# Rework of the last MLP chunk (plain column half interleaved with a seven-product half), the norm, SGU-load and token-scale schedule that follows from it, and the start-up instructions

A Trainium2 kernel in Tile, reviewed for correctness before it was run.

## The reference

~~~python
import jax, jax.numpy as jnp
from jax import lax
import numpy as np
D_MODEL = 2048
BATCH = 1
SEQ = 256
DEPTH = 2
CHUNK = 64
N_MIXERS = 2
N_HEADS = 16
HEAD_DIM = D_MODEL // N_HEADS
Q_BLOCK = 128
SGU_CHUNK = 128
SGU_WIDTH = D_MODEL
SGU_GROUPS = 16
SGU_GROUP_DIM = SGU_WIDTH // SGU_GROUPS
D_FF = 4 * D_MODEL
N_FOX = (DEPTH + 1) // 2
N_SGU = DEPTH // 2
EPS = 1e-6
NEG_INF = -1e30
kernel_name = "fox_gmlp_interleaved_hybrid"
def rmsnorm(x, g):
    xf = x.astype(jnp.float32)
    y = xf * lax.rsqrt(jnp.mean(xf * xf, axis=-1, keepdims=True) + EPS)
    return (y * g.astype(jnp.float32)).astype(x.dtype)
def forgetting_attention(h, w_in, b_f, g_q, g_k, w_out):
    B, S, _ = h.shape
    proj = h @ w_in
    q, k, v, f_logit = jnp.split(proj, [D_MODEL, 2 * D_MODEL, 3 * D_MODEL], axis=-1)
    q = q.reshape(B, S, N_HEADS, HEAD_DIM)
    k = k.reshape(B, S, N_HEADS, HEAD_DIM)
    v = v.reshape(B, S, N_HEADS, HEAD_DIM)
    q = rmsnorm(q, g_q).astype(jnp.float32) * (HEAD_DIM ** -0.5)
    k = rmsnorm(k, g_k).astype(jnp.float32)
    log_f = jax.nn.log_sigmoid((f_logit + b_f).astype(jnp.float32))
    c = jnp.cumsum(log_f, axis=1).transpose(0, 2, 1)
    outs = []
    for i in range(S // Q_BLOCK):
        q0 = i * Q_BLOCK
        kend = q0 + Q_BLOCK
        qb = q[:, q0:kend]
        kb = k[:, :kend]
        vb = v[:, :kend]
        s = jnp.einsum('bqhd,bkhd->bhqk', qb, kb)
        s = s + (c[:, :, q0:kend, None] - c[:, :, None, :kend])
        q_pos = q0 + jnp.arange(Q_BLOCK)
        k_pos = jnp.arange(kend)
        mask = k_pos[None, :] <= q_pos[:, None]
        s = jnp.where(mask[None, None], s, NEG_INF)
        p = jax.nn.softmax(s, axis=-1)
        outs.append(jnp.einsum('bhqk,bkhd->bqhd', p.astype(vb.dtype), vb))
    o = jnp.concatenate(outs, axis=1).reshape(B, S, D_MODEL)
    return o @ w_out
def spatial_gating(h, w_in, b_in, g_v, w_s, b_s, w_out):
    B, S, _ = h.shape
    uv = jax.nn.gelu(h @ w_in + b_in)
    u, v = jnp.split(uv, 2, axis=-1)
    n_chunks = S // SGU_CHUNK
    v = v.reshape(B, n_chunks, SGU_CHUNK, SGU_GROUPS, SGU_GROUP_DIM)
    v = rmsnorm(v, g_v)
    tril = jnp.tril(jnp.ones((SGU_CHUNK, SGU_CHUNK), dtype=bool))
    w_causal = jnp.where(tril[None], w_s, jnp.zeros_like(w_s))
    mixed = jnp.einsum('gts,bnsgd->bntgd', w_causal, v)
    mixed = mixed + b_s.T[None, None, :, :, None]
    gated = u * mixed.reshape(B, S, SGU_WIDTH)
    return gated @ w_out
def squared_relu_mlp(h, w1, w2):
    a = jax.nn.relu(h @ w1)
    return (a * a) @ w2
def setup_inputs(seed: int = 0) -> dict:
    key = jax.random.key(seed)
    ks = jax.random.split(key, 20)
    f32 = jnp.float32
    d_in = D_MODEL ** -0.5
    x = jax.random.normal(ks[0], (BATCH, SEQ, D_MODEL), f32)
    g_mix = 1.0 + 0.05 * jax.random.normal(ks[1], (DEPTH, D_MODEL), f32)
    g_mlp = 1.0 + 0.05 * jax.random.normal(ks[2], (DEPTH, D_MODEL), f32)
    fox_w_in = d_in * jax.random.normal(ks[3], (N_FOX, D_MODEL, 3 * D_MODEL + N_HEADS), f32)
    fox_b_f = jnp.linspace(2.0, 6.0, N_HEADS, dtype=f32)[None, :] + 0.1 * jax.random.normal(ks[4], (N_FOX, N_HEADS), f32)
    fox_g_q = 1.0 + 0.05 * jax.random.normal(ks[5], (N_FOX, HEAD_DIM), f32)
    fox_g_k = 1.0 + 0.05 * jax.random.normal(ks[6], (N_FOX, HEAD_DIM), f32)
    fox_w_out = d_in * jax.random.normal(ks[7], (N_FOX, D_MODEL, D_MODEL), f32)
    sgu_w_in = d_in * jax.random.normal(ks[8], (N_SGU, D_MODEL, 2 * SGU_WIDTH), f32)
    sgu_b_in = 0.02 * jax.random.normal(ks[9], (N_SGU, 2 * SGU_WIDTH), f32)
    sgu_g_v = 1.0 + 0.05 * jax.random.normal(ks[10], (N_SGU, SGU_GROUPS, SGU_GROUP_DIM), f32)
    sgu_w_s = 0.5 * SGU_CHUNK ** -0.5 * jax.random.normal(ks[11], (N_SGU, SGU_GROUPS, SGU_CHUNK, SGU_CHUNK), f32)
    sgu_b_s = 1.0 + 0.1 * jax.random.normal(ks[12], (N_SGU, SGU_GROUPS, SGU_CHUNK), f32)
    sgu_w_out = SGU_WIDTH ** -0.5 * jax.random.normal(ks[13], (N_SGU, SGU_WIDTH, D_MODEL), f32)
    mlp_w1 = d_in * jax.random.normal(ks[14], (DEPTH, D_MODEL, D_FF), f32)
    mlp_w2 = 0.5 * D_FF ** -0.5 * jax.random.normal(ks[15], (DEPTH, D_FF, D_MODEL), f32)
    return {"x": x, "g_mix": g_mix, "g_mlp": g_mlp,
            "fox_w_in": fox_w_in, "fox_b_f": fox_b_f, "fox_g_q": fox_g_q, "fox_g_k": fox_g_k, "fox_w_out": fox_w_out,
            "sgu_w_in": sgu_w_in, "sgu_b_in": sgu_b_in, "sgu_g_v": sgu_g_v, "sgu_w_s": sgu_w_s, "sgu_b_s": sgu_b_s, "sgu_w_out": sgu_w_out,
            "mlp_w1": mlp_w1, "mlp_w2": mlp_w2}
def reference(x, g_mix, g_mlp, fox_w_in, fox_b_f, fox_g_q, fox_g_k, fox_w_out,
              sgu_w_in, sgu_b_in, sgu_g_v, sgu_w_s, sgu_b_s, sgu_w_out, mlp_w1, mlp_w2):
    for i in range(DEPTH):
        h = rmsnorm(x, g_mix[i])
        j = i // N_MIXERS
        if i % N_MIXERS == 0:
            x = x + forgetting_attention(h, fox_w_in[j], fox_b_f[j], fox_g_q[j], fox_g_k[j], fox_w_out[j])
        else:
            x = x + spatial_gating(h, sgu_w_in[j], sgu_b_in[j], sgu_g_v[j], sgu_w_s[j], sgu_b_s[j], sgu_w_out[j])
        h = rmsnorm(x, g_mlp[i])
        x = x + squared_relu_mlp(h, mlp_w1[i], mlp_w2[i])
    return x
_drawn_inputs = setup_inputs
def setup_inputs(seed=0):
    import zlib
    import numpy as np
    out = dict(_drawn_inputs(seed))
    spreads = {}
    factors = {'fox_g_q': 3.941, 'fox_g_k': 4.481, 'sgu_b_in': 5.017, 'sgu_g_v': 6.966}
    for name, (base, spread) in spreads.items():
        noise = np.random.default_rng([zlib.crc32(name.encode()), seed]).standard_normal(out[name].shape)
        drawn = base * np.exp(spread * noise) if base else spread * noise
        out[name] = __import__('jax').numpy.asarray(drawn.astype(out[name].dtype))
    for name, factor in factors.items():
        out[name] = (out[name] * factor).astype(out[name].dtype)
    return out
~~~

## The kernel before

This version passed the check below.

Parts that the change does not touch are left out, as marked.

~~~python
from contextlib import ExitStack
import concourse.bass as bass
import concourse.tile as tile
from concourse import mybir
from concourse.masks import make_identity
F32 = mybir.dt.float32
F32R = mybir.dt.float32r
AF = mybir.ActivationFunctionType
ALU = mybir.AluOpType
AX = mybir.AxisListType
P = 128
D = 2048
S = 256
NT = S // P
KB = D // P
HEADS = 16
HD = D // HEADS
DFF = 4 * D
NSL = 512
GH = 4
EPS = 1e-6
NEG_INF = -1e30
C_GMIX0, C_GMLP0, C_GMIX1, C_GMLP1 = 0, 16, 32, 48
C_GQ, C_GK, C_GV, C_BU, C_BF = 64, 65, 66, 82, 98
N_PAR = 114
HALF = 1024
STAGE_BUFS = 4
SPLIT_BUFS = 4
SPLIT_AHEAD = 3
LOAD_AHEAD = SPLIT_AHEAD + STAGE_BUFS - 1
MC = 8
UNITS = (2, 2, 2, 2, 2, 2, 2, 0)
class Build:
    def __init__(self, tc, ins, out):
        self.tc, self.nc, self.ins, self.out = tc, tc.nc, ins, out
        self.halves = []
        self.steps = []
        self.sums = {}
        self.quads = {}
        self.tasks = {}
        self.split = {}
        self.staged = {}
    def load(self, i):
        if i >= len(self.halves) or i in self.staged or callable(self.halves[i]):
            return
        st = self.p_stage.tile([P, HALF], F32, name="w_stage")
        self.staged[i] = st
# ... lines 48 to 50 left out
    def sum_up(self, i):
        for fn in self.sums.get(i, ()):
            fn()
    def split_hi(self, i):
        if i >= len(self.halves):
            return
        if callable(self.halves[i]):
            self.staged[i] = self.halves[i]()
        hi = self.p_split.tile([P, HALF], F32R, name="w_hi", bufs=SPLIT_BUFS + 1)
        self.split[i] = [hi, None]
        for sl in self.pieces(i):
            self.nc.scalar.copy(out=hi[:, sl], in_=self.staged[i][:, sl])
    def split_lo(self, i):
        if i >= len(self.halves):
            return
        st, hi = self.staged[i], self.split[i][0]
        lo = self.split[i][1] = self.p_split.tile([P, HALF], F32R, name="w_lo")
        for sl in self.pieces(i):
            self.nc.vector.tensor_tensor(out=lo[:, sl], in0=st[:, sl], in1=hi[:, sl].bitcast(F32), op=ALU.subtract)
    def pieces(self, i):
        n = 2 if i < 2 else 1
        w = HALF // n
        return [slice(j * w, (j + 1) * w) for j in range(n)]
    def at(self, step, fn):
        self.tasks.setdefault(step, []).append(fn)
    def unit_x(self, chunks, opnd, done, by_token=False):
        nc = self.nc
        acc = []
        for c, src in enumerate(chunks):
            for h in range(2):
                i = len(self.halves)
                self.halves.append(src[:, h * HALF:(h + 1) * HALF])
                def work(i=i, k0=c * 4 + h * 2):
                    if not acc:
                        acc.extend(self.acc() for _ in range(NT))
                    hi, lo = self.split[i]
                    o = getattr(self, opnd)
                    order = [(k, t) for k in range(2) for t in range(NT)]
                    if by_token and k0 == KB - 2:
                        order.sort(key=lambda kt: kt[1])
                    for k, t in order:
                        kb = k0 + k
                        ws = slice(k * NSL, (k + 1) * NSL)
                        xh = o[:, kb, 0, t * P:(t + 1) * P]
                        xl = o[:, kb, 1, t * P:(t + 1) * P]
                        nc.tensor.matmul(out=acc[t], lhsT=xh, rhs=hi[:, ws], start=(kb == 0), stop=False)
                        nc.tensor.matmul(out=acc[t], lhsT=xh, rhs=lo[:, ws], start=False, stop=False)
                        nc.tensor.matmul(out=acc[t], lhsT=xl, rhs=hi[:, ws], start=False, stop=(kb == KB - 1))
                self.steps.append(work)
        last = len(self.steps) - 1
        self.at(last, lambda: done(acc, last))
        return last
    def mm_w(self, i, acc, kb, opnd):
        nc = self.nc
# ... lines 105 to 107 left out
        nc.tensor.matmul(out=acc, lhsT=hi[:, ws], rhs=o[:, kb, :, :].rearrange("p a s -> p (a s)"),
                         start=(kb == 0), stop=False)
        nc.tensor.matmul(out=acc[:, 0:S], lhsT=lo[:, ws], rhs=o[:, kb, 0, :], start=False, stop=(kb == KB - 1))
    def chunk_w(self, src, opnd, done):
# ... lines 112 to 124 left out
    def acc(self):
        return self.p_acc.tile([P, NSL], F32, name="acc")
    def aux(self):
        return self.p_aux.tile([P, NSL], F32, name="aux")
    def rsqrt(self, ss, n, inv, name):
        nc = self.nc
        v = self.small.tile([P, n], F32, name=name + "_v")
        r = self.small.tile([P, n], F32, name=name)
# ... lines 133 to 135 left out
    def square_sum(self, ss, t, n):
        junk = self.tmp.tile([P, 2, S], F32, name="m_a").rearrange("p a s -> p (a s)")
        self.nc.scalar.activation(out=junk, in_=self.x[:, t, n * NSL:(n + 1) * NSL], func=AF.Square,
                                  accum_out=ss[:, t, n:n + 1])
    def total_rsqrt(self, ss, key):
        tot = self.small.tile([P, NT], F32, name="tot_" + key)
        self.nc.vector.tensor_reduce(out=tot, in_=ss, axis=AX.X, op=ALU.add)
        self.r[key] = self.rsqrt(tot, NT, 1.0 / D, "r_" + key)
    def h_init(self, i):
        for k in (2 * i, 2 * i + 1):
            self.put_scaled(self.xT[:, k * S:(k + 1) * S], C_GMIX0, k)
    def put_scaled(self, src, gcol, kb):
        nc = self.nc
        g = self.par[:, gcol + kb:gcol + kb + 1]
# ... lines 150 to 152 left out
    def put_parts(self, src, hi, lo):
        nc = self.nc
        nc.scalar.copy(out=hi, in_=src)
        nc.vector.tensor_tensor(out=lo, in0=src, in1=hi.bitcast(F32), op=ALU.subtract)
    def residual(self, n, acc, scale, out=False):
        nc = self.nc
        for t in range(NT):
# ... lines 160 to 170 left out
    def next_norm(self, n, step, gcol, key):
        nc = self.nc
        if n == 0:
            self.ss[key] = self.small.tile([P, NT, 4], F32, name="ss_" + key)
# ... lines 175 to 217 left out
    def alloc_a(self):
        self.A = self.p_a.tile([P, KB, 2, S], F32R, name="A")
    def x_norm(self):
        nc = self.nc
        ss = self.small.tile([P, NT, 4], F32, name="ss_mix0")
# ... lines 223 to 230 left out
    def fox_f(self):
        nc = self.nc
        wf = self.att.tile([P, GH, S + P], F32, name="scores").rearrange("p h s -> p (h s)")
        wf = wf[:, 0:KB * HEADS].rearrange("p (k h) -> p k h", h=HEADS)
        nc.sync.dma_start(out=wf, in_=self.ins["fox_f"].rearrange("p (k h) -> p k h", h=HEADS))
        f = self.att.tile([P, KB, 2, HEADS], F32R, name="f_parts")
        sel = self.small.tile([2 * HEADS, HEADS], F32, name="sel")
        z = self.att.tile([P, GH, S + P], F32, name="probsT").rearrange("p h s -> p (h s)")[0:2 * HEADS, 0:2 * S]
# ... lines 239 to 258 left out
    def fox_f_gate(self):
        nc = self.nc
        n = NT * HEADS
        T = lambda name: self.small.tile([P, n], F32, name=name)
# ... lines 263 to 278 left out
    def fox_c(self):
# ... lines 280 to 286 left out
        self.c = self.small.tile([P, NT * HEADS], F32, name="c_tok")
# ... lines 288 to 291 left out
        nct = self.att.tile([P, GH, P], F32, name="tt0").rearrange("p h s -> p (h s)")[0:HEADS, 0:S]
        nc.vector.tensor_scalar(out=nct, in0=pt[0:HEADS, 0:S], scalar1=-1.0, scalar2=None, op0=ALU.mult)
        nc.gpsimd.dma_start(out=self.c_dram, in_=nct)
    def fox_bias(self, g):
        nc = self.nc
        self.cb = self.att.tile([P, GH, S], F32, name="cb")
        rows = self.c_dram[g * GH:(g + 1) * GH, :].rearrange("h s -> (h s)").unsqueeze(0)
        nc.gpsimd.dma_start(out=self.cb.rearrange("p h s -> p (h s)"), in_=rows.broadcast_to([P, GH * S]))
    def fox_mask(self):
        nc, cb = self.nc, self.cb
        t0 = self.t0 = self.att.tile([P, GH, P], F32, name="tt0")
# ... lines 303 to 305 left out
    def fox_qk(self, g, w, acc, step):
# ... lines 307 to 309 left out
        q = self.att.tile([P, NT * GH, HD], F32, name="qk_nat")
        sq = self.att.tile([P, NT * GH, HD], F32, name="qk_sq")
# ... lines 312 to 315 left out
        ss = self.small.tile([P, NT * GH], F32, name="ss_qk")
        nc.vector.tensor_reduce(out=ss, in_=sq, axis=AX.X, op=ALU.add)
        r = self.rsqrt(ss, NT * GH, 1.0 / HD, "r_qk")
        qT = self.att.tile([P, GH, S], F32, name=nm + "T")
# ... lines 320 to 339 left out
    def fox_v(self, g, acc, step):
        r0 = self.r["mix0"]
        self.v = self.att.tile([P, NT, GH * HD], F32, name="v_nat")
        for t in range(NT):
            self.nc.scalar.activation(out=self.v[:, t, :], in_=acc[t], func=AF.Copy, scale=r0[:, t:t + 1])
    def fox_scores(self, g, hp):
        nc = self.nc
        if hp == 0:
            self.s = self.att.tile([P, GH, S + P], F32, name="scores")
# ... lines 349 to 363 left out
    def fox_softmax(self, g):
        nc, s = self.nc, self.s
        parts = (slice(0, P), slice(P, P + S))
        nmax = self.small.tile([P, 2, GH], F32, name="nmax")
        den = self.small.tile([P, 2, GH], F32, name="den")
        rden = self.small.tile([P, 2, GH], F32, name="rden")
# ... lines 370 to 381 left out
    def fox_pT(self, g, hp):
        nc = self.nc
        if hp == 0:
            self.pT = self.att.tile([P, GH, S + P], F32, name="probsT")
# ... lines 386 to 391 left out
    def fox_av(self, g, hp):
        nc = self.nc
        ps = self.aux()
        for j in range(2):
            h = 2 * hp + j
            nc.tensor.matmul(out=ps[:, j * S:(j + 1) * S], lhsT=self.v[:, 0, h * HD:(h + 1) * HD],
                             rhs=self.pT[:, h, 0:S], start=True, stop=False)
            nc.tensor.matmul(out=ps[:, j * S + P:(j + 1) * S], lhsT=self.v[:, 1, h * HD:(h + 1) * HD],
                             rhs=self.pT[:, h, S:S + P], start=False, stop=True)
        kb = g * GH + 2 * hp
        src = ps.rearrange("p (h s) -> p h s", s=S)
        self.put_parts(src, self.A[:, kb:kb + 2, 0, :], self.A[:, kb:kb + 2, 1, :])
    def out_proj(self, name, gcol, key):
        for n in range(4):
            def done(acc, step, n=n):
                self.residual(n, acc, None)
                tr = self.next_norm(n, step, gcol, key)
                self.at(step + (2 if n < 3 else 1), tr)
            self.unit_x([self.ins[name][n * 4 + c] for c in range(4)], "A", done)
    def pair_w3(self, srcs, done, late=False):
        nc = self.nc
        i = len(self.halves)
        acc = []
        index = {}
        def run(parts, new):
            for c, h in new:
                index[c, h] = len(self.halves)
                self.halves.append(srcs[c][:, h * HALF:(h + 1) * HALF])
            def work():
                if not acc:
                    if late:
                        acc.extend(self.acc()[:, 0:S] for _ in range(2))
                    else:
                        bank = self.acc()
                        acc.extend((bank[:, 0:S], bank[:, S:2 * S], bank))
                for c, a, b in parts:
                    for kb in range(a, b):
                        hi, lo = self.split[index[c, kb // 8]]
                        ws = slice((kb % 8) * P, (kb % 8 + 1) * P)
                        xh, xl = self.H[:, kb, 0, :], self.H[:, kb, 1, :]
                        nc.tensor.matmul(out=acc[c], lhsT=hi[:, ws], rhs=xh, start=(kb == 0), stop=False)
                        nc.tensor.matmul(out=acc[c], lhsT=hi[:, ws], rhs=xl, start=False, stop=False)
                        nc.tensor.matmul(out=acc[c], lhsT=lo[:, ws], rhs=xh, start=False, stop=(kb == KB - 1))
            self.steps.append(work)
        if late:
            run([(0, 0, 8)], [(0, 0)])
            yield
            run([(0, 8, 12), (1, 0, 4)], [(0, 1)])
            yield
            run([(1, 4, 12)], [(1, 0)])
            yield
            run([(0, 12, 16), (1, 12, 16)], [(1, 1)])
        else:
            for c in range(2):
                for h in range(2):
                    run([(c, 8 * h, 8 * h + 8)], [(c, h)])
                    if (c, h) != (1, 1):
                        yield
        self.at(len(self.steps) - 1, lambda: done(acc))
        yield
    def relu2(self, c, p):
        nc = self.nc
        rb2 = self.rb.unsqueeze(1).broadcast_to([P, 2, S])
        def done(acc):
            a = self.tmp.tile([P, 2, S], F32, name="m_a")
            if len(acc) == 3:
                nc.vector.scalar_tensor_tensor(out=a, in0=acc[2].rearrange("p (b s) -> p b s", s=S), scalar=0.0, in1=rb2,
                                               op0=ALU.max, op1=ALU.mult)
            else:
                for j in range(2):
                    nc.vector.scalar_tensor_tensor(out=a[:, j, :], in0=acc[j], scalar=0.0, in1=self.rb,
                                                   op0=ALU.max, op1=ALU.mult)
            nc.scalar.activation(out=a, in_=a, func=AF.Square)
            o = self.A[:, 8 * (c % 2):8 * (c % 2) + 8, :, :].rearrange("p (q k) a s -> p q k a s", q=2)[:, :, p, :, :]
            nc.scalar.copy(out=o[:, :, 0, :], in_=a)
            self.at(self.now + 1, lambda: self.quarters(c, p, a, o))
        return done
    def quarters(self, c, p, a, o):
        nc = self.nc
        nc.vector.tensor_tensor(out=o[:, :, 1, :], in0=a, in1=o[:, :, 0, :].bitcast(F32), op=ALU.subtract)
        if not (self.by_sums(c, 0) or self.by_sums(c, 1)):
            return
        s = self.sp.tile([P, 4, P], F32, name="sums")
        a11, a21, a12, a22 = a[:, 0, 0:P], a[:, 0, P:S], a[:, 1, 0:P], a[:, 1, P:S]
        nc.vector.tensor_tensor(out=s[:, 0], in0=a22, in1=a21, op=ALU.subtract)
        nc.vector.scalar_tensor_tensor(out=s[:, 1], in0=s[:, 0], scalar=-1.0, in1=a11, op0=ALU.mult, op1=ALU.subtract)
        nc.vector.tensor_tensor(out=s[:, 2], in0=a11, in1=a21, op=ALU.subtract)
        nc.vector.tensor_tensor(out=s[:, 3], in0=a12, in1=s[:, 1], op=ALU.add)
        d = self.SC[:, c % 2, p, :, :, :]
        nc.scalar.copy(out=d[:, :, 0, :], in_=s)
        self.at(self.now + 1, lambda: nc.vector.tensor_tensor(out=d[:, :, 1, :], in0=s, in1=d[:, :, 0, :].bitcast(F32),
                                                              op=ALU.subtract))
    def token_r(self, key):
        nc = self.nc
        r = self.r[key]
        dg = self.tmp.tile([P, 2, S], F32, name="m_a")[:, 0, :]
        for t in range(NT):
            nc.vector.tensor_scalar(out=dg[:, t * P:(t + 1) * P], in0=self.ident, scalar1=r[:, t:t + 1], scalar2=None,
                                    op0=ALU.mult)
        ps = self.aux()
        nc.tensor.matmul(out=ps[:, 0:S], lhsT=self.UO[:, P:2 * P], rhs=dg, start=True, stop=True)
        nc.scalar.copy(out=self.rb, in_=ps[:, 0:S])
    def add_x(self, t, n, bank, op=ALU.add, out=False):
        for a in range(0, NSL, NSL // 2 if out == 2 else NSL):
            w = NSL // 2 if out == 2 else NSL
            xs = self.x[:, t, n * NSL + a:n * NSL + a + w]
            self.nc.vector.tensor_tensor(out=xs, in0=xs, in1=bank[:, a:a + w], op=op)
            if out:
                self.nc.sync.dma_start(out=self.out[t * P:(t + 1) * P, n * NSL + a:n * NSL + a + w], in_=xs)
    def w2_quad(self, l, c, n, q):
        return self.ins["w2"][((l * MC + c) // 2 * 4 + n) * 4 + c % 2 * 2 + q]
    def sum_unit(self, l, c, u, out):
        nc = self.nc
        n0, n1 = 2 * u, 2 * u + 1
        bank, quad = {}, {}
        first, last = {}, {}
        def blk(q, t):
            def get(k):
                b = 8 * (c % 2) + 4 * q + k
                return self.A[:, b, 0, t * P:(t + 1) * P], self.A[:, b, 1, t * P:(t + 1) * P]
            return get
        def summed(n):
            return lambda k: (self.SC[:, c % 2, k, n, 0, :], self.SC[:, c % 2, k, n, 1, :])
        plan = (("p1", "Q", 0, "b11", blk(0, 0), ((0, n0, ALU.add),)),
                ("p3", "C12", 0, "b22", summed(3), ((0, n1, ALU.add),)),
                ("p2", "C11", 0, "b21", blk(1, 0), ((0, n0, ALU.add),)),
                ("p6", "Q", 1, "b22", summed(1), ((1, n0, ALU.add),)),
                ("p7", "R", 0, "b11", summed(2), ((1, n1, ALU.subtract),)),
                ("p5", "Q", 2, "b12", summed(0), ((0, n1, ALU.subtract), (1, n1, ALU.subtract))),
                ("p4", "R", 1, "b21", blk(1, 1), ((1, n0, ALU.add),)))
        ends = ((0, n0, "C11"), (0, n1, "Q"), (1, n0, "R"), (1, n1, "Q"))
        for name, bname, before, b, x, adds in plan:
            for j in range(2):
                i = len(self.halves)
                self.halves.append(lambda b=b, j=j: quad[b][:, j * HALF:(j + 1) * HALF])
                def work(i=i, j=j, bname=bname, before=before, x=x):
                    if bname not in bank:
                        bank[bname] = self.aux() if bname in "QR" else self.acc()
                    hi, lo = self.split[i]
                    for k in range(2):
                        xh, xl = x(2 * j + k)
                        ws = slice(k * NSL, (k + 1) * NSL)
                        for m, (s, w) in enumerate(((xh, hi), (xh, lo), (xl, hi))):
                            nc.tensor.matmul(out=bank[bname], lhsT=s, rhs=w[:, ws], start=(before == j == k == m == 0),
                                             stop=(j == k == 1 and m == 2), skip_group_check=True)
                self.steps.append(work)
                step = len(self.steps) - 1
                first.setdefault(name, step)
                last[name] = step
                if j == 1:
                    for t, n, op in adds:
                        self.at(step + 1, lambda t=t, n=n, op=op, bname=bname: self.add_x(
                            t, n, bank[bname], op, out and (t, n, bname) in ends))
                yield
        def load(b, n, q):
            t = quad[b] = self.sp.tile([P, 2 * HALF], F32, name=b)
            nc.sync.dma_start(out=t, in_=self.w2_quad(l, c, n, q))
        ahead = dict(b11=9, b22=9, b21=9, b12=13)
        for b, n, q, use, free in (("b11", n0, 0, "p1", "p7"), ("b22", n1, 1, "p3", "p6"), ("b21", n0, 1, "p2", "p4"),
                                   ("b12", n1, 0, "p2", "p5")):
            step = max(first[use] - SPLIT_AHEAD - ahead[b], self.free.get(b, 0), 0)
            self.quads.setdefault(step, []).append(lambda b=b, n=n, q=q: load(b, n, q))
            self.free[b] = last[free] - SPLIT_AHEAD + 1
            if b == "b12":
                self.quads.setdefault(step + 3, []).append(lambda: nc.gpsimd.dma_start(
                    out=quad["b12"], in_=self.w2_quad(l, c, n0, 0), accum_op=ALU.add))
        def sums(o, x, y, op):
            return lambda: nc.vector.tensor_tensor(out=quad[o], in0=quad[x], in1=quad[y], op=op)
        def dma_sum(o, x):
            return lambda: nc.gpsimd.dma_start(out=quad[o], in_=quad[x], accum_op=ALU.add)
        t2 = first["p6"] - 1
        self.sums.setdefault(t2, []).append(sums("b22", "b22", "b12", ALU.add))
        self.sums.setdefault(first["p7"] - 1, []).append(sums("b11", "b22", "b11", ALU.subtract))
        self.sums.setdefault(t2 + 2, []).append(dma_sum("b21", "b22"))
        assert t2 > last["p3"] and t2 + 1 > last["p2"] and first["p7"] - 1 > last["p1"]
    def plain_unit(self, l, c, u, out, ended):
        nc = self.nc
        for n in (2 * u, 2 * u + 1):
            acc = []
            for q in range(2):
                for h in range(2):
                    i = len(self.halves)
                    self.halves.append(self.w2_quad(l, c, n, q)[:, h * HALF:(h + 1) * HALF])
                    def work(i=i, q=q, h=h, acc=acc, n=n):
                        if not acc:
                            acc.extend(self.acc() for _ in range(NT))
                        hi, lo = self.split[i]
                        order = [(k, t) for k in range(2) for t in range(NT)]
                        if out and n == 3 and q == h == 1:
                            order.sort(key=lambda kt: kt[1])
                        for k, t in order:
                            b = 8 * (c % 2) + 4 * q + 2 * h + k
                            xh, xl = (self.A[:, b, a, t * P:(t + 1) * P] for a in range(2))
                            ws = slice(k * NSL, (k + 1) * NSL)
                            for m, (s, w) in enumerate(((xh, hi), (xh, lo), (xl, hi))):
                                nc.tensor.matmul(out=acc[t], lhsT=s, rhs=w[:, ws], start=(q == h == k == m == 0),
                                                 stop=(q == h == k == 1 and m == 2))
                    self.steps.append(work)
                    if (q, h) == (1, 1):
                        step = len(self.steps) - 1
                        def done(acc=acc, n=n, step=step):
                            for t in range(NT):
                                self.add_x(t, n, acc[t], out=out and (2 if n == 3 else 1))
                            if ended:
                                ended(n, step)
                        self.at(step, done)
                    yield
    def by_sums(self, c, u):
        return UNITS[c] > u
    def second(self, l, c, out, ended):
        for u in range(2):
            if self.by_sums(c, u):
                yield from self.sum_unit(l, c, u, out)
            else:
                yield from self.plain_unit(l, c, u, out, ended)
    def first(self, l, c):
        for p in range(4):
            b = (l * MC + c) * 8 + p
            yield from self.pair_w3([self.ins["w1"][b], self.ins["w1"][b + 4]], self.relu2(c, p), late=c == p == 0)
    @staticmethod
    def merge(a, na, b, nb):
        i = j = 0
        while i < na or j < nb:
            if j >= nb or (i < na and i * nb <= j * na):
                next(a)
                i += 1
            else:
                next(b)
                j += 1
        for g in (a, b):
            assert next(g, None) is None
    def mlp(self, l, key, gcol, nkey):
        s0 = len(self.steps)
        self.free = dict.fromkeys(("b11", "b12", "b21", "b22"), s0 + 1)
        def begin():
            self.end_mix()
            self.sp = self.mix()
            self.SC = self.sp.tile([P, 2, 4, 4, 2, P], F32R, name="SC")
        self.at(s0, begin)
        self.at(s0 + 2, lambda: self.token_r(key))
        def ended(n, step):
            self.at(step + 2, self.next_norm(n, step, gcol, nkey))
        for _ in self.first(l, 0):
            pass
        for c in range(MC):
            n2 = sum(14 if self.by_sums(c, u) else 8 for u in range(2))
            end = c == MC - 1
            g2 = self.second(l, c, end and nkey is None, ended if end and nkey is not None else None)
            if c < MC - 1:
                self.merge(self.first(l, c + 1), 16, g2, n2)
                continue
            for j in range(n2):
                next(g2)
            assert next(g2, None) is None
            e = len(self.steps) - 1
            if self.by_sums(c, 0) and nkey is not None:
                for n in range(2):
                    self.at(e - 5 + n, lambda n=n, e=e: self.at(e - 3 + n, self.next_norm(n, 0, gcol, nkey)))
    def sgu(self):
        nc, ins = self.nc, self.ins
        s0 = len(self.steps)
        self.at(s0 - 11, self.sgu_load)
        for n in range(4):
            self.unit_x([ins["sgu_v"][n * 4 + c] for c in range(4)], "H",
                        lambda acc, step, n=n: self.sgu_v(n, acc, step))
        self.at(s0 + 14, lambda: self.token_r("mix1"))
        for kb in range(16):
            self.chunk_w(ins["sgu_u"][kb], "H", lambda acc, step, kb=kb: self.sgu_u(kb, acc, step))
        self.out_proj("sgu_out", C_GMLP1, "mlp1")
    def sgu_load(self):
        nc = self.nc
        self.end_mix()
        self.sg = self.mix()
        self.wsT = self.sg.tile([P, 16, P], F32, name="wsT")
        nc.sync.dma_start(out=self.wsT, in_=self.ins["sgu_ws"])
        self.mixT = self.sg.tile([P, 16, S], F32, name="mixT")
        nc.vector.tensor_tensor(out=self.wsT, in0=self.wsT,
                                in1=self.UO[:, 0:P].unsqueeze(1).broadcast_to([P, 16, P]), op=ALU.mult)
    def sgu_v(self, n, acc, step):
        nc = self.nc
        r = self.r["mix1"]
        bv = self.sg.tile([P, NSL], F32, name="bv")
        bs = self.sg.tile([P, 4, P], F32, name="bs")
        nc.scalar.dma_start(out=bv, in_=self.ins["sgu_bv"][n])
        nc.scalar.dma_start(out=bs, in_=self.ins["sgu_bs"][n])
        v = self.sg.tile([P, NT, 4, HD], F32, name="v_sg")
        sq = self.sg.tile([P, NT, 4, HD], F32, name="v_sq")
        for t in range(NT):
            vt = v[:, t].rearrange("p g d -> p (g d)")
            nc.vector.scalar_tensor_tensor(out=vt, in0=acc[t], scalar=r[:, t:t + 1], in1=bv, op0=ALU.mult,
                                           op1=ALU.add)
            nc.scalar.activation(out=vt, in_=vt, func=AF.Gelu_apprx_tanh)
        ss = self.small.tile([P, NT * 4], F32, name="ss_v")
        v8, sq8 = v.rearrange("p t g d -> p (t g) d"), sq.rearrange("p t g d -> p (t g) d")
        def norm1():
            nc.vector.tensor_tensor(out=sq8, in0=v8, in1=v8, op=ALU.mult)
            nc.vector.tensor_reduce(out=ss, in_=sq8, axis=AX.X, op=ALU.add)
            self.rv = self.rsqrt(ss, NT * 4, 1.0 / HD, "r_v")
        def norm2():
            nc.vector.tensor_tensor(out=sq8, in0=v8, in1=self.rv.unsqueeze(2).broadcast_to([P, NT * 4, HD]),
                                    op=ALU.mult)
        def mix():
            for gp in range(2):
                ps = self.aux()
                for j in range(2):
                    g = 2 * gp + j
                    for t in range(NT):
                        nc.tensor.matmul(out=ps[:, j * S + t * P:j * S + (t + 1) * P], lhsT=sq[:, t, g, :],
                                         rhs=self.wsT[:, 4 * n + g, :], start=True, stop=True)
                for j in range(2):
                    g = 2 * gp + j
                    gv = self.par[:, C_GV + 4 * n + g:C_GV + 4 * n + g + 1]
                    nc.vector.scalar_tensor_tensor(
                        out=self.mixT[:, 4 * n + g, :].rearrange("p (t s) -> p t s", t=NT),
                        in0=ps[:, j * S:(j + 1) * S].rearrange("p (t s) -> p t s", t=NT), scalar=gv,
                        in1=bs[:, g, :].unsqueeze(1).broadcast_to([P, NT, P]), op0=ALU.mult, op1=ALU.add)
        self.at(step + 1, norm1)
        self.at(step + 3, norm2)
        self.at(step + 5, mix)
    def sgu_u(self, kb, acc, step):
        nc = self.nc
        part = self.tmp.tile([P, 2, S], F32, name="m_a")[:, 0, :]
        a = self.sg.tile([P, S], F32, name="u_a", bufs=3)
        nc.scalar.copy(out=part, in_=acc[:, S:2 * S])
        nc.vector.tensor_tensor(out=a, in0=acc[:, 0:S], in1=part, op=ALU.add)
        nc.vector.tensor_tensor(out=a, in0=a, in1=self.rb, op=ALU.mult)
        def gelu():
            nc.scalar.activation(out=a, in_=a, func=AF.Gelu_apprx_tanh, bias=self.par[:, C_BU + kb:C_BU + kb + 1])
        def gate():
            nc.vector.tensor_tensor(out=a, in0=a, in1=self.mixT[:, kb, :], op=ALU.mult)
        def parts():
            self.put_parts(a, self.A[:, kb, 0, :], self.A[:, kb, 1, :])
# ... lines 724 to 726 left out
    def run(self):
        tc, nc, ins = self.tc, self.nc, self.ins
        with ExitStack() as ctx:
            pool = lambda name, bufs, **kw: ctx.enter_context(tc.tile_pool(name=name, bufs=bufs, **kw))
# ... lines 731 to 740 left out
            self.mix = lambda: mix.enter_context(tc.tile_pool(name="mix", bufs=1))
# ... lines 742 to 744 left out
            self.H = const.tile([P, KB, 2, S], F32R, name="H")
            self.x = const.tile([P, NT, D], F32, name="x_res")
            self.par = const.tile([P, N_PAR], F32, name="par")
            self.c_dram = dram.tile([HEADS, S], F32, name="c_dram")
            self.ident = const.tile([P, P], F32, name="ident")
            self.tri = const.tile([P, P], F32, name="tri")
            self.UO = const.tile([P, 2 * P], F32, name="UO")
            self.mhalf = const.tile([P, 8], F32, name="mhalf")
            self.gq = const.tile([P, 1], F32, name="gq")
            self.rb = const.tile([P, S], F32, name="rb")
            self.fox()
            self.out_proj("fox_out", C_GMLP0, "mlp0")
            self.mlp(0, "mlp0", C_GMIX1, "mix1")
            self.sgu()
            self.mlp(1, "mlp1", None, None)
            staged = [i for i, src in enumerate(self.halves) if not callable(src)]
            self.loads = {}
            for m, i in enumerate(staged):
                if m >= LOAD_AHEAD:
                    self.loads.setdefault(staged[m - STAGE_BUFS] - SPLIT_AHEAD + 1, []).append(i)
            with tc.manual_schedule():
                nc.gpsimd.dma_start(out=self.par, in_=ins["par"])
                xT = self.xT = self.p_a.tile([P, 2 * KB * S], F32, name="A")
                for i in range(KB // 2):
                    sl = slice(2 * i * S, 2 * (i + 1) * S)
                    nc.sync.dma_start(out=xT[:, sl], in_=ins["xT"][:, sl])
                    if i < STAGE_BUFS:
                        self.load(i)
                nc.gpsimd.memset(self.UO, 1.0)
                nc.gpsimd.memset(self.mhalf, -0.5)
                nc.scalar.copy(out=self.gq, in_=self.mhalf[:, 0:1])
                warm = self.aux()
                for i in range(4):
                    nc.tensor.matmul(out=warm[:, 0:2 * P], lhsT=self.UO[:, 0:P], rhs=self.UO, start=True, stop=True)
                make_identity(nc, self.ident)
                nc.gpsimd.memset(self.tri, 0.0)
                nc.gpsimd.affine_select(out=self.tri, in_=self.tri, compare_op=ALU.is_ge, fill=NEG_INF, base=0,
                                        pattern=[[-1, P]], channel_multiplier=1)
                nc.gpsimd.affine_select(out=self.UO[:, 0:P], in_=self.UO[:, 0:P], compare_op=ALU.is_ge, fill=0.0,
                                        base=0, pattern=[[1, P]], channel_multiplier=-1)
                for i in range(STAGE_BUFS, LOAD_AHEAD):
                    self.load(i)
                for i in range(SPLIT_AHEAD):
                    self.h_init(i)
                    self.split_hi(i)
                    self.split_lo(i)
                nc.vector.tensor_scalar(out=self.gq, in0=self.par[:, C_GQ:C_GQ + 1], scalar1=float(HD) ** -0.5,
                                        scalar2=None, op0=ALU.mult)
                self.split_hi(SPLIT_AHEAD)
                i = 0
                while i < len(self.steps) or any(s >= i for s in self.tasks):
                    self.now = i
                    for fn in self.quads.get(i, ()):
                        fn()
                    for j in self.loads.get(i, ()):
                        self.load(j)
                    if i + SPLIT_AHEAD < KB // 2:
# ... lines 802 to 804 left out
                    self.split_hi(i + SPLIT_AHEAD + 1)
                    if i < len(self.steps):
                        self.steps[i]()
                    for fn in self.tasks.get(i, ()):
                        fn()
                    i += 1
def _x_chunks(w):
    n = w.shape[1] // NSL
    v = w.reshape(4, 4, P, n, NSL).transpose(3, 0, 2, 1, 4)
    return v.reshape(n * 4, P, 4 * NSL)
def _w_chunks(w):
    n = w.shape[1] // P
    return w.reshape(KB, P, n, P).transpose(2, 1, 0, 3).reshape(n, P, KB * P)
def _lay_out(i):
    import numpy as np
    cols = lambda a: np.reshape(a, (-1, P)).T
    wi = i["fox_w_in"][0]
    qkv = wi[:, :3 * D].reshape(D, 3, 4, NSL).transpose(0, 2, 1, 3).reshape(D, 3 * D)
    sw, sb = i["sgu_w_in"][0], i["sgu_b_in"][0]
    par = [cols(i["g_mix"][0]), cols(i["g_mlp"][0]), cols(i["g_mix"][1]), cols(i["g_mlp"][1]),
           cols(i["fox_g_q"][0]), cols(i["fox_g_k"][0]), cols(i["sgu_g_v"][0]), cols(sb[:D]),
           np.broadcast_to(i["fox_b_f"][0], (P, HEADS))]
    x = i["x"][0]
    a = {
        "x": x.reshape(NT, P, D).transpose(1, 0, 2).reshape(P, NT * D),
        "xT": x.T.reshape(KB, P, S).transpose(1, 0, 2).reshape(P, KB * S),
        "par": np.concatenate(par, axis=1),
        "fox_in": _x_chunks(qkv),
        "fox_f": wi[:, 3 * D:].reshape(KB, P, HEADS).transpose(1, 0, 2).reshape(P, KB * HEADS),
# ... lines 834 to 839 left out
        "sgu_ws": i["sgu_w_s"][0].transpose(2, 0, 1),
        "sgu_bv": np.broadcast_to(sb[D:].reshape(4, 1, NSL), (4, P, NSL)),
        "sgu_bs": np.broadcast_to(i["sgu_b_s"][0].reshape(4, 1, 4, P), (4, P, 4, P)),
    }
    return {k: np.ascontiguousarray(v) for k, v in a.items()}
def kernel(**inputs):
    import numpy as np
    import concourse.bacc as bacc
    from concourse.bass_utils import run_bass_kernel_spmd
    laid = _lay_out({k: np.asarray(v) for k, v in inputs.items()})
    nc = bacc.Bacc("TRN2", target_bir_lowering=False, num_devices=1)
    arrays, ins = {}, {}
    for name, a in laid.items():
        arrays[f"in_{name}"] = a
        ins[name] = nc.dram_tensor(f"in_{name}", a.shape, mybir.dt.from_np(a.dtype), kind="ExternalInput").ap()
    out = nc.dram_tensor("out_0", (S, D), F32, kind="ExternalOutput").ap()
# ... lines 856 to 860 left out
~~~

## The change

The last feed-forward chunk used to run entirely as plain products. It now runs columns n=0,1 plainly and n=2,3 with the seven-product scheme, with the steps of the two merged so that one covers the other's latency. The `UNITS` table and its helpers go away, and the next norm, `sgu_load` and the `wsT` masking move later to suit. At start-up the parameter load moves to the scalar queue and two memsets move to the vector engine, taking them off GpSimd.

~~~diff
--- before.py
+++ after.py
@@ -1,5 +1,6 @@
 from contextlib import ExitStack
+from itertools import chain, islice
 import concourse.bass as bass
 import concourse.tile as tile
 from concourse import mybir
 from concourse.masks import make_identity
@@ -28,9 +29,8 @@
 SPLIT_BUFS = 4
 SPLIT_AHEAD = 3
 LOAD_AHEAD = SPLIT_AHEAD + STAGE_BUFS - 1
 MC = 8
-UNITS = (2, 2, 2, 2, 2, 2, 2, 0)
 class Build:
     def __init__(self, tc, ins, out):
         self.tc, self.nc, self.ins, self.out = tc, tc.nc, ins, out
         self.halves = []
@@ -468,10 +468,8 @@
         return done
     def quarters(self, c, p, a, o):
         nc = self.nc
         nc.vector.tensor_tensor(out=o[:, :, 1, :], in0=a, in1=o[:, :, 0, :].bitcast(F32), op=ALU.subtract)
-        if not (self.by_sums(c, 0) or self.by_sums(c, 1)):
-            return
         s = self.sp.tile([P, 4, P], F32, name="sums")
         a11, a21, a12, a22 = a[:, 0, 0:P], a[:, 0, P:S], a[:, 1, 0:P], a[:, 1, P:S]
         nc.vector.tensor_tensor(out=s[:, 0], in0=a22, in1=a21, op=ALU.subtract)
         nc.vector.scalar_tensor_tensor(out=s[:, 1], in0=s[:, 0], scalar=-1.0, in1=a11, op0=ALU.mult, op1=ALU.subtract)
@@ -518,9 +516,9 @@
                 ("p6", "Q", 1, "b22", summed(1), ((1, n0, ALU.add),)),
                 ("p7", "R", 0, "b11", summed(2), ((1, n1, ALU.subtract),)),
                 ("p5", "Q", 2, "b12", summed(0), ((0, n1, ALU.subtract), (1, n1, ALU.subtract))),
                 ("p4", "R", 1, "b21", blk(1, 1), ((1, n0, ALU.add),)))
-        ends = ((0, n0, "C11"), (0, n1, "Q"), (1, n0, "R"), (1, n1, "Q"))
+        ends = {(0, n0, "C11"): 1, (0, n1, "Q"): 1, (1, n0, "R"): 2, (1, n1, "Q"): 1}
         for name, bname, before, b, x, adds in plan:
             for j in range(2):
                 i = len(self.halves)
                 self.halves.append(lambda b=b, j=j: quad[b][:, j * HALF:(j + 1) * HALF])
@@ -540,9 +538,9 @@
                 last[name] = step
                 if j == 1:
                     for t, n, op in adds:
                         self.at(step + 1, lambda t=t, n=n, op=op, bname=bname: self.add_x(
-                            t, n, bank[bname], op, out and (t, n, bname) in ends))
+                            t, n, bank[bname], op, out and ends.get((t, n, bname), 0)))
                 yield
         def load(b, n, q):
             t = quad[b] = self.sp.tile([P, 2 * HALF], F32, name=b)
             nc.sync.dma_start(out=t, in_=self.w2_quad(l, c, n, q))
@@ -576,10 +574,8 @@
                         if not acc:
                             acc.extend(self.acc() for _ in range(NT))
                         hi, lo = self.split[i]
                         order = [(k, t) for k in range(2) for t in range(NT)]
-                        if out and n == 3 and q == h == 1:
-                            order.sort(key=lambda kt: kt[1])
                         for k, t in order:
                             b = 8 * (c % 2) + 4 * q + 2 * h + k
                             xh, xl = (self.A[:, b, a, t * P:(t + 1) * P] for a in range(2))
                             ws = slice(k * NSL, (k + 1) * NSL)
@@ -590,21 +586,13 @@
                     if (q, h) == (1, 1):
                         step = len(self.steps) - 1
                         def done(acc=acc, n=n, step=step):
                             for t in range(NT):
-                                self.add_x(t, n, acc[t], out=out and (2 if n == 3 else 1))
+                                self.add_x(t, n, acc[t], out=out)
                             if ended:
                                 ended(n, step)
                         self.at(step, done)
                     yield
-    def by_sums(self, c, u):
-        return UNITS[c] > u
-    def second(self, l, c, out, ended):
-        for u in range(2):
-            if self.by_sums(c, u):
-                yield from self.sum_unit(l, c, u, out)
-            else:
-                yield from self.plain_unit(l, c, u, out, ended)
     def first(self, l, c):
         for p in range(4):
             b = (l * MC + c) * 8 + p
             yield from self.pair_w3([self.ins["w1"][b], self.ins["w1"][b + 4]], self.relu2(c, p), late=c == p == 0)
@@ -627,31 +615,28 @@
             self.end_mix()
             self.sp = self.mix()
             self.SC = self.sp.tile([P, 2, 4, 4, 2, P], F32R, name="SC")
         self.at(s0, begin)
-        self.at(s0 + 2, lambda: self.token_r(key))
+        self.at(s0 + 3, lambda: self.token_r(key))
         def ended(n, step):
             self.at(step + 2, self.next_norm(n, step, gcol, nkey))
         for _ in self.first(l, 0):
             pass
         for c in range(MC):
-            n2 = sum(14 if self.by_sums(c, u) else 8 for u in range(2))
-            end = c == MC - 1
-            g2 = self.second(l, c, end and nkey is None, ended if end and nkey is not None else None)
             if c < MC - 1:
-                self.merge(self.first(l, c + 1), 16, g2, n2)
+                second = chain(self.sum_unit(l, c, 0, False), self.sum_unit(l, c, 1, False))
+                self.merge(self.first(l, c + 1), 16, second, 28)
                 continue
-            for j in range(n2):
-                next(g2)
-            assert next(g2, None) is None
-            e = len(self.steps) - 1
-            if self.by_sums(c, 0) and nkey is not None:
-                for n in range(2):
-                    self.at(e - 5 + n, lambda n=n, e=e: self.at(e - 3 + n, self.next_norm(n, 0, gcol, nkey)))
+            out = nkey is None
+            self.merge(self.plain_unit(l, c, 0, out, None if out else ended), 8, self.sum_unit(l, c, 1, out), 14)
+            if not out:
+                e = len(self.steps) - 1
+                for n in range(2, 4):
+                    self.at(e - 1 + n, lambda n=n, e=e: self.at(e + 1 + n, self.next_norm(n, 0, gcol, nkey)))
     def sgu(self):
         nc, ins = self.nc, self.ins
         s0 = len(self.steps)
-        self.at(s0 - 11, self.sgu_load)
+        self.at(s0 + 1, self.sgu_load)
         for n in range(4):
             self.unit_x([ins["sgu_v"][n * 4 + c] for c in range(4)], "H",
                         lambda acc, step, n=n: self.sgu_v(n, acc, step))
         self.at(s0 + 14, lambda: self.token_r("mix1"))
@@ -664,10 +649,10 @@
         self.sg = self.mix()
         self.wsT = self.sg.tile([P, 16, P], F32, name="wsT")
         nc.sync.dma_start(out=self.wsT, in_=self.ins["sgu_ws"])
         self.mixT = self.sg.tile([P, 16, S], F32, name="mixT")
-        nc.vector.tensor_tensor(out=self.wsT, in0=self.wsT,
-                                in1=self.UO[:, 0:P].unsqueeze(1).broadcast_to([P, 16, P]), op=ALU.mult)
+        self.at(self.now + 5, lambda: nc.vector.tensor_tensor(
+            out=self.wsT, in0=self.wsT, in1=self.UO[:, 0:P].unsqueeze(1).broadcast_to([P, 16, P]), op=ALU.mult))
     def sgu_v(self, n, acc, step):
         nc = self.nc
         r = self.r["mix1"]
         bv = self.sg.tile([P, NSL], F32, name="bv")
@@ -762,17 +747,17 @@
             for m, i in enumerate(staged):
                 if m >= LOAD_AHEAD:
                     self.loads.setdefault(staged[m - STAGE_BUFS] - SPLIT_AHEAD + 1, []).append(i)
             with tc.manual_schedule():
-                nc.gpsimd.dma_start(out=self.par, in_=ins["par"])
+                nc.scalar.dma_start(out=self.par, in_=ins["par"])
+                nc.vector.memset(self.UO, 1.0)
+                nc.vector.memset(self.mhalf, -0.5)
                 xT = self.xT = self.p_a.tile([P, 2 * KB * S], F32, name="A")
                 for i in range(KB // 2):
                     sl = slice(2 * i * S, 2 * (i + 1) * S)
                     nc.sync.dma_start(out=xT[:, sl], in_=ins["xT"][:, sl])
                     if i < STAGE_BUFS:
                         self.load(i)
-                nc.gpsimd.memset(self.UO, 1.0)
-                nc.gpsimd.memset(self.mhalf, -0.5)
                 nc.scalar.copy(out=self.gq, in_=self.mhalf[:, 0:1])
                 warm = self.aux()
                 for i in range(4):
                     nc.tensor.matmul(out=warm[:, 0:2 * P], lhsT=self.UO[:, 0:P], rhs=self.UO, start=True, stop=True)
~~~

## The check

The check is the build for the chip, then a run in the instruction-level simulator with its race detector on. The run must end, and the outputs must be finite and agree with the reference within bounds. The ways it can end:

A. it passes
B. a data race: two accesses to the same memory (SBUF, PSUM or DRAM) that nothing orders, a PSUM bank conflict among them
C. a semaphore race: a wait that different increments can meet, or an increment or clear that is not ordered with a wait and can change what the wait sees
D. deadlock or hang: instructions wait on each other for ever, whether the build finds the cycle, the simulator stops, or the run times out
E. NaN or inf turns up in an output or on the way
F. wrong values: finite, but they differ from the reference by more than the check allows
G. a read of memory that was never written or still holds another tile's data, or an access out of bounds
H. the build refuses the kernel: no space, an operand or instruction that the hardware rules do not allow, or a check of the builder such as low-precision accumulation
I. the chip stops the program with an error

## The review, before the run

**Step order of the last chunk.** Let s1 be its first step. `merge(plain, 8, sum, 14)` places the plain steps at s1+0, 3, 6, 9, 11, 14, 17, 20. The product steps are p1 at +1,+2; p3 at +4,+5; p2 at +7,+8; p6 at +10,+12; p7 at +13,+15; p5 at +16,+18; p4 at +19,+21. The generators yield exactly 8 and 14 times, so the closing asserts in `merge` hold. With e = s1+21, SGU starts at s0 = s1+22.

**Weight quads (one slot each).** Chunk 6 starts at t = s1-44.
- Its last splits of b11, b12 and b21 run at steps t+34, t+37 and t+40. The new loads fall at t+35, t+38 and t+41, because `self.free[b]` binds.
- b22 is last read at t+30 by the `b11` sum and by the scalar engine's final split, and at t+31 by the vector engine's final split. Its DMA read is issued at t+29. It reloads at t+36.
- Each load is emitted after every earlier reader and before its first split; p1 is split at t+41.
- The unit's own assert holds: t2 = s1+9 exceeds p3's last step s1+5, s1+10 exceeds s1+8, and s1+12 exceeds s1+2.

**PSUM.** Plain n=0 holds two `acc` banks. C12 is added out at +6, before C11 opens at +7, so three are live. The second plain pair opens at +11, after the adds at +9. Q lives from +1 to +19 and R from +13 to s0. The transposes for n=0 run at +11 beside Q only, and those for n=1 run at s0 after R's add. The pool sizes are not shown. Three `acc` slots suffice, and two `aux` slots suffice if each transpose bank is drained in turn. The partial reads of Q and R are ordered by tile tracking, and the Trainium skill's PSUM page allows a synchronised read in the middle of a group.

**Algebra and final writes.** Expanding the plan gives A11B11+A12B21, A11B12+A12B22, A21B11+A22B21 and A21B12+A22B22. It uses the same unsigned `w2_quad` data as the plain unit. The last adds are C11 for (0,n0), Q for (0,n1) and (1,n1), and R for (1,n0), matching `ends`. Every output slice is stored once, after its last add. `out=True` is not equal to 2, so the plain unit stores full width.

**Next norm.** For n=0,1 the norm starts at +9 and +20. For n=2 it starts at e+1, in the same task list as p4's add. That add was appended during planning, ahead of the norm task, so x is complete. H slices land at s1+11, s0, s0+2 and s0+3, and are first read at s0, s0+2, s0+4 and s0+6. All are in time.

**Least trusted place.** `self.next_norm(n, 0, gcol, nkey)` now covers n=3 with a step of 0. Its body is left out. If it books `total_rsqrt` relative to `step` when n==3, that task lies in the past and `self.r["mix1"]` is missing at s0+7, which would be a Python failure in the build. If the total is done directly or inside the transpose function, it is ready by s0+3. The removed branch also passed 0, but only for n=0,1. `fox_v` shows that a `step` argument may simply go unused.

**SGU load.** `sgu_load` at s0+1 closes the pool holding SC and the quads. The last SC matmul is at s1+18 and the last quad split is at s1+18, both already emitted. The `wsT` DMA therefore waits only on earlier work. Masking is at s0+6, the first use at s0+12, and `self.sg` is first needed again at s0+7.

**token_r at s0+3.** It is appended before the first pair's `done` at the same step, so `rb` is written before `relu2` reads it.

**Quarters for chunk 7.** The SC low part is finished in the tasks of s1, ahead of p3 at s1+4.

**Start-up.** The vector memsets precede the scalar copy, the warm-up matmuls and the GpSimd selects. The `par` load is an ordinary queue change. All are tracked by tile dependencies.

**Numerics.** Fifteen of sixteen column halves per MLP use sums instead of fourteen, and split operands are kept throughout, so the added error is small.

Chances: A 0.79, B 0.03, C 0.01, D 0.04, E 0.01, F 0.03, G 0.02, H 0.06, I 0.01.

Forecast: A

## The result

The version passed the check. It also gave the right result on a Trainium2 chip.

## An earlier try

An earlier version of this change deadlocked:

~~~text
DeadlockException: Deadlock detected!
  line 841, in kernel: with tile.TileContext(nc) as tc:
~~~

From that version to this one:

~~~diff
--- before.py
+++ after.py
@@ -629,35 +629,35 @@
             out = nkey is None
             self.merge(self.plain_unit(l, c, 0, out, None if out else ended), 8, self.sum_unit(l, c, 1, out), 14)
             if not out:
                 e = len(self.steps) - 1
                 for n in range(2, 4):
                     self.at(e - 1 + n, lambda n=n, e=e: self.at(e + 1 + n, self.next_norm(n, 0, gcol, nkey)))
     def sgu(self):
         nc, ins = self.nc, self.ins
         s0 = len(self.steps)
-        self.at(s0 - 11, self.sgu_load)
+        self.at(s0 + 1, self.sgu_load)
         for n in range(4):
             self.unit_x([ins["sgu_v"][n * 4 + c] for c in range(4)], "H",
                         lambda acc, step, n=n: self.sgu_v(n, acc, step))
         self.at(s0 + 14, lambda: self.token_r("mix1"))
         for kb in range(16):
             self.chunk_w(ins["sgu_u"][kb], "H", lambda acc, step, kb=kb: self.sgu_u(kb, acc, step))
         self.out_proj("sgu_out", C_GMLP1, "mlp1")
     def sgu_load(self):
         nc = self.nc
         self.end_mix()
         self.sg = self.mix()
         self.wsT = self.sg.tile([P, 16, P], F32, name="wsT")
         nc.sync.dma_start(out=self.wsT, in_=self.ins["sgu_ws"])
         self.mixT = self.sg.tile([P, 16, S], F32, name="mixT")
-        nc.vector.tensor_tensor(out=self.wsT, in0=self.wsT,
-                                in1=self.UO[:, 0:P].unsqueeze(1).broadcast_to([P, 16, P]), op=ALU.mult)
+        self.at(self.now + 5, lambda: nc.vector.tensor_tensor(
+            out=self.wsT, in0=self.wsT, in1=self.UO[:, 0:P].unsqueeze(1).broadcast_to([P, 16, P]), op=ALU.mult))
     def sgu_v(self, n, acc, step):
         nc = self.nc
         r = self.r["mix1"]
         bv = self.sg.tile([P, NSL], F32, name="bv")
         bs = self.sg.tile([P, 4, P], F32, name="bs")
         nc.scalar.dma_start(out=bv, in_=self.ins["sgu_bv"][n])
         nc.scalar.dma_start(out=bs, in_=self.ins["sgu_bs"][n])
         v = self.sg.tile([P, NT, 4, HD], F32, name="v_sg")
         sq = self.sg.tile([P, NT, 4, HD], F32, name="v_sq")
~~~

## Which parts matter

Each of these was run through the same check:

- the change without its part at lines 668 to 774 (from `nc.vector.tensor_tensor(out=self.wsT, in0=self.wsT,`) of the kernel before: passed the check

## Why

**The pool swap for the SGU weights.** This place decides the result, and the earlier try shows it. `sgu_load` calls `self.end_mix()`, opens a new `mix` pool, and writes `wsT` first with `nc.sync.dma_start(out=self.wsT, in_=self.ins["sgu_ws"])`. That write needs the space of the closed pool, which holds `SC` and the weight quads. It must therefore wait for the accesses to all the tiles of the closed pool.

Let s1 be the first step of the last chunk. `merge(plain, 8, sum, 14)` makes 22 steps, so s0 = s1+22. In code order:
- The last read of `SC` is p5's second half at s1+18.
- The last low split of a quad (`b21`, for p4's second half at s1+21) comes at s1+18, counting `SPLIT_AHEAD` back. The call itself is in lines left out.

The earlier try kept `self.at(s0 - 11, self.sgu_load)`, which is now s1+11. The waiter stands first in code: the `wsT` DMA, with the mask on the vector engine directly behind it. The holders stand later: p6's second half, p7 and p5 reading `SC`, and the vector low splits of `b11` (p7's second half), `b12` and `b21`, which those products or p4 need. The mask waits for the DMA, the DMA waits for the holders, and the vector holders sit behind the mask in the same in-order queue. That closes a cycle. The tool says only "Deadlock detected!", so this path is worked out from the code.

In the kernel before, the last chunk was 16 plain steps. There s0-11 was s1+5, after the last use of `SC` and the quads. The offset depended on the kind of step in the tail.

At s0+1 every holder precedes the DMA in code. The fix also moved the mask to `self.now + 5`. The run without lines 668 to 774 kept the immediate mask, and the old start-up code, and passed. So the delay is not needed, which points to the later load as the part that matters. The delay alone with s0-11 was not run; the mask would fall at s1+16, still ahead of the low split at s1+18.

**The delayed mask.** It runs at s0+6, and the first `mix` reads `wsT` at s0+12. Placed after that, the first products would use unmasked weights and give wrong finite values (not run).

**The next norm.** For n=2 the norm runs at e+1, in the same task list as p4's last add. The add is appended inside `merge` and the norm afterwards, so x is complete. The transposed slices for n=2 and n=3 arrive at s0+2 and s0+3 and are read from s0+4 and s0+6. One step earlier for n=2 would have started the norm before p4's product was added (not run). The pass also settles that `next_norm(n, 0, gcol, nkey)` works for n=3, though its body is mostly left out.

**`token_r` at s0+3.** Here s0 is the first step of the MLP itself. The late first pair finishes in the same step. `self.at(s0 + 3, ...)` is registered before `self.first(l, 0)`, so `rb` is written before `relu2` reads it. At s0+4, as far as the printed code shows, layer 0 would read an unwritten `rb` and layer 1 the scale left by the SGU (not run).

**PSUM.** Q is opened by p1 alone (`before == j == k == m == 0`), and later products add to it. It is read between products, which the Trainium skill's PSUM page permits when synchronised. C12 is drained at +6 before C11 opens at +7. The second plain pair opens at +11, after C11's add at +9.

**Output stores.** `ends` names the last add of each of the four blocks. A missing key would leave a block unstored (not run). `out=True` does not equal 2, so plain blocks store at full width.

**Not settled.** The evidence does not show the pool sizes, or which old tile's bytes `wsT` took. No run tested s0-11 in the new 22-step tail with the old start-up code.

## On a chip

The chip run gave the right result, so for that run nothing stayed open. A simulator pass alone would leave open how accumulating DMAs such as `accum_op=ALU.add` into `quad["b12"]` behave on silicon, where the Trainium skill's DMA page says an accumulate that is not ordered with another access of the same bytes can lose writes. One run does not cover other timings.

## The review in hindsight

The forecast was right. The step that decided it: "The last SC matmul is at s1+18 and the last quad split is at s1+18, both already emitted. The `wsT` DMA therefore waits only on earlier work." The earlier try confirms that this ordering was the dangerous one: with the load at s1+11 the build deadlocked. The step list at the top of the review (p5 at +16,+18 and p4 at +19,+21) is what made the check possible.

One real flaw is the ranking. The review put its least trust in `next_norm` with a step of 0 and gave the pool swap one short paragraph near the end. It did not ask what the old offset, s0-11, would have done in the new 22-step tail, though its own numbers answer that: p6's second half, p7 and p5 were still to read `SC`. Doubt about `next_norm` was fair, since its body is left out, but the visible code already marked the pool swap as the place with a deadlock close by.

## What to carry to other kernels

When a change alters which steps form the tail of a phase, recompute every offset counted back from the next phase, above all one that closes a pool and opens another in its space. List the last access, read or write, of each tile in the old pool, and require the first write of the new pool to come after all of them in code order. If an in-order engine consumes the new tile ahead of its own remaining reads of the old pool, suspect a deadlock at build and trace the waits for a cycle.
